# A change to a kernel

A Trainium2 kernel in raw Bass. Each change is traced through the code before it is run; then its result is given, and at the end why.

## The inputs

From the reference program:

~~~python
D_MODEL = 1024
BATCH = 1
SEQ = 256
DEPTH = 1
RWKV_WIDTH = D_MODEL // 2
RWKV_HEAD = 64
RWKV_HEADS = RWKV_WIDTH // RWKV_HEAD
DECAY_RANK = 64
AAA_RANK = 64
GATE_RANK = 128
RWKV_SPLITS = (RWKV_WIDTH, 2 * RWKV_WIDTH, 3 * RWKV_WIDTH,
               3 * RWKV_WIDTH + DECAY_RANK, 3 * RWKV_WIDTH + DECAY_RANK + AAA_RANK)
N_RWKV_COLS = 3 * RWKV_WIDTH + DECAY_RANK + AAA_RANK + GATE_RANK
LNX_EPS = 64e-5
S5_WIDTH = D_MODEL // 2
S5_GROUP = 16
S5_GROUPS = S5_WIDTH // S5_GROUP
S5_STATE = 64
STEP_MIN = 1e-3
STEP_MAX = 1e-1
N_IN_COLS = N_RWKV_COLS + S5_WIDTH + 2 * D_MODEL
D_FF = 256 * ((8 * D_MODEL // 3 + 255) // 256)
CONV_WIDTH = 3
NORM_EPS = 1e-6
DEPTH_2 = 2
CTX_LEN = 256
GRID_W = 64
GLA_HEADS = 4
GLA_KEY = D_MODEL // 2
GLA_VAL = D_MODEL
GLA_DK = GLA_KEY // GLA_HEADS
GLA_DV = GLA_VAL // GLA_HEADS
GLA_GATE_RANK = 16
GLA_TAU = 16.0
GLA_CHUNK = 64
MLA_HEADS = D_MODEL // 128
MLA_Q_RANK = 3 * D_MODEL // 8
MLA_KV_RANK = D_MODEL // 4
MLA_NOPE = 128
def setup_inputs(seed=0):
    out = dict(first_inputs(seed))
    for name, value in second_inputs(seed + 1).items():
        if name != "x":
            out[name + "_2"] = value
    return out
def setup_inputs(seed=0):
    import zlib
    import numpy as np
    out = dict(_drawn_inputs(seed))
    spreads = {}
    factors = {'b_gate': 8.0,
     'rwkv_w2': 8.0,
     'rwkv_lnx_b': 4.528,
     's5_a_re': 8.0,
     's5_b_glu': 8.0,
     'ffn_conv_b': 3.477,
     'ctx_2': 8.0,
     'c_ctx_2': 8.0,
     'b_ada_2': 6.305,
     'b_in_2': 8.0,
     'gla_wa_f_2': 8.0,
     'gla_ba_f_2': 44.443,
     'gla_wa_b_2': 8.0,
     'gla_ba_b_2': 33.67,
     'gla_norm_g_2': 8.0,
     'mla_q_norm_2': 8.0,
     'mla_kv_norm_2': 8.0,
     'mla_wuq_2': 8.0,
     'mla_wukv_2': 6.327,
     'mla_wo_2': 6.447,
     'conv_dw_2': 2.856,
     'conv_db_2': 8.0,
     'conv_ln_g_2': 35.404,
     'conv_ln_b_2': 64.0,
     'ffn_db_2': 8.0}
    for name, (base, spread) in spreads.items():
        noise = np.random.default_rng([zlib.crc32(name.encode()), seed]).standard_normal(out[name].shape)
        drawn = base * np.exp(spread * noise) if base else spread * noise
        out[name] = __import__('jax').numpy.asarray(drawn.astype(out[name].dtype))
    for name, factor in factors.items():
        out[name] = (out[name] * factor).astype(out[name].dtype)
    return out
~~~

## The kernel

This version passes the check below. Parts that the changes do not touch are left out, as marked.

~~~python
from contextlib import ExitStack
import numpy as np
import concourse.bass as bass
from concourse import mybir
P = 128
F32 = mybir.dt.float32
U32 = mybir.dt.uint32
ALU = mybir.AluOpType
ACT = mybir.ActivationFunctionType
AX_X = mybir.AxisListType.X
D = 1024
DT = D // P
# ... lines 13 to 27 left out
GH, GDK, GDV = 4, 128, 256
LEVELS = 7
# ... lines 30 to 61 left out
def shape_tables():
# ... lines 63 to 75 left out
    for back in (0, 1):
# ... lines 77 to 80 left out
        for lev in range(LEVELS):
            m = 64 >> lev
            own = (r // (2 * m) == c // (2 * m)) & ((r % (2 * m) >= m) == bool(back))
            asks = (i % (2 * m) >= m) != bool(back)
# ... lines 85 to 97 left out
GLA_COLS = 2 * P
HALF = P // 2
TWO_MASK = 2 * GLA_COLS
TWO_ROPE = TWO_MASK + 2 * LEVELS * HALF
TWO_TURN = TWO_ROPE + 2 * TX
TWO_COLS = TWO_TURN + 2 * P
# ... lines 104 to 143 left out
class Steps:
    def __init__(self, sem, table):
        self.sem, self.table, self.n = sem, table, 0
    def step(self, name=None):
        self.n += 1
        if name is not None:
            self.table[name] = (self.sem, self.n)
        return 1
def build(nc, t_in, out, known):
    table, stream, slab_last, job_of = {}, [], {}, {}
    ctx = ExitStack()
    with ctx:
# ... lines 156 to 158 left out
        sem = lambda n: ctx.enter_context(nc.semaphore(n))
        vector_steps, scalar_steps, pool_steps = sem("vector_steps"), sem("scalar_steps"), sem("pool_steps")
# ... lines 161 to 195 left out
        T, A, V, G = (Steps(x, table) for x in "TAVG")
# ... lines 197 to 200 left out
        def at(step):
            return step_of(step)[1]
# ... lines 203 to 251 left out
        ph = alloc(9, 2, S5_TILES)
# ... lines 253 to 275 left out
        two = alloc(TWO_COLS)
# ... lines 277 to 283 left out
        att = v_bias.rearrange("p (d h c) -> p d h c", d=2, h=GH)
        e_top = top[0]
        E = alloc(GH, 9, P)
        QK = alloc(GH, LEVELS, P)
# ... lines 288 to 292 left out
        O = alloc(8, 512)
# ... lines 294 to 345 left out
        def open_job(key, hold=False):
            while jobs[0] % BANKS in held:
                jobs[0] += 1
            b = jobs[0] % BANKS
            jobs[0] += 1
            if hold:
                held.add(b)
            if b in bank_job:
                pe.wait_ge(*step_of(("free", bank_job[b])))
            bank_job[b] = key
            job_of[key] = b
            return ps[:, b, :]
        open_slabs = []
        def close_job(key):
            for s in open_slabs:
                slab_last[s] = ("job", key)
            open_slabs.clear()
            return T.step(("job", key))
# ... lines 364 to 408 left out
                        ins.then_inc(tensor_jobs, T.step(("job", key)) if j < len(jobs_) - 1 else close_job(key))
        def bank(key):
            return ps[:, job_of[key], :]
# ... lines 412 to 426 left out
            act.wait_ge(tensor_jobs, at(("job", (tag, "ms"))))
# ... lines 428 to 460 left out
        def a_proj1(which, js):
            for j in js:
                dst = Ubr[:, 2 * j:2 * j + 2, :] if which == "u" else pj[:, 2 * j:2 * j + 2, 1:TX + 1]
                act.wait_ge(tensor_jobs, at(("job", (which, j))))
                act.copy(dst, bank((which, j)).rearrange("p (a b) -> p a b", b=TX)).then_inc(scalar_steps, A.step(("free", (which, j))))
        def a_gate1(j):
            act.wait_ge(tensor_jobs, at(("job", ("g", j))))
# ... lines 468 to 478 left out
        def a_prep():
# ... lines 480 to 484 left out
                    act.wait_ge(tensor_jobs, at(("job", (n, j))))
# ... lines 486 to 488 left out
            for j in range(2):
                act.wait_ge(tensor_jobs, at(("job", ("zg", j))))
                act.copy(r4["gg"][:, 2 * j:2 * j + 2, :], bank(("zg", j)).rearrange("p (a b) -> p a b", b=TX)).then_inc(scalar_steps, A.step(("free", ("zg", j))))
# ... lines 492 to 502 left out
            act.wait_ge(tensor_jobs, at(("job", ("ss", 1))))
# ... lines 504 to 555 left out
                ve.wait_ge(tensor_jobs, at(("job", ("ss", j))))
# ... lines 557 to 585 left out
                ve.wait_ge(tensor_jobs, at(("job", ("bo", j))))
# ... lines 587 to 589 left out
        HALVES = (slice(0, 64), slice(64, 128))
# ... lines 591 to 603 left out
        def a_tr():
            for n in ("v", "At", "Bt", "Kt"):
                for tt in range(2):
                    act.wait_ge(tensor_jobs, at(("job", ("tr", n, tt))))
                    act.copy(tm[n][:, tt, :], bank(("tr", n, tt))).then_inc(scalar_steps, A.step(("free", ("tr", n, tt))))
# ... lines 609 to 617 left out
        def t_gram():
            for n, lh, rh in GRAM:
                o = [open_job(("gr", n, e)) for e in range(2)]
                for u in range(8):
                    tt, m = u // 4, u % 4
                    for e, q in ((0, 0), (1, 1), (0, 1), (1, 0)):
                        rows, toks = HALVES[e], slice(tt * P + q * 64, tt * P + q * 64 + 64)
# ... lines 625 to 634 left out
                    ve.wait_ge(tensor_jobs, at(("job", ("gr", n, e))))
# ... lines 636 to 666 left out
        def a_chain(s, e):
            res, lh, rh, who = CHAIN[s]
            act.wait_ge(tensor_jobs, at(("job", ("ch", s, e))))
            act.copy(flat(mats(e, res)), bank(("ch", s, e))).then_inc(scalar_steps, A.step(("free", ("ch", s, e))))
# ... lines 671 to 673 left out
            ve.wait_ge(tensor_jobs, at(("job", ("ch", s, e))))
# ... lines 675 to 677 left out
                ve.tensor_tensor(flat(mats(e, res)), flat(mats(e, res)), o, ALU.add).then_inc(vector_steps, V.step(("free", ("ch", s, e))))
# ... lines 679 to 710 left out
        def a_apply():
            for e in range(2):
                act.wait_ge(tensor_jobs, at(("job", ("w", e))))
                act.copy(flat(mats(e, "W")), bank(("w", e))).then_inc(scalar_steps, A.step(("free", ("w", e))))
# ... lines 715 to 717 left out
                act.wait_ge(tensor_jobs, at(("job", ("tat", q))))
# ... lines 719 to 723 left out
                act.wait_ge(tensor_jobs, at(("job", ("u0", e))))
# ... lines 725 to 730 left out
        def t_serial():
            pe.wait_ge(scalar_steps, at(("free", ("u0", 1))))
            for c in range(4):
                tt, rows = c // 2, HALVES[c % 2]
                if c:
                    pe.wait_ge(vector_steps, at(("ST", c)))
                    o = open_job(("us", c))
                    for m in range(RT):
                        ins = pe.matmul(o[rows, m * P:(m + 1) * P], TAT[:, m, c * 64:(c + 1) * 64], ST[:, c, m, :], start=True, stop=True)
                    ins.then_inc(tensor_jobs, close_job(("us", c)))
                if c < 3:
                    o = open_job(("su", c))
                    for m in range(RT):
                        pe.matmul(o[:, m * P:(m + 1) * P], tm["Kt"][rows, tt, m * P:(m + 1) * P], tm["v"][rows, tt, m * P:(m + 1) * P],
# ... lines 745 to 747 left out
                    for m in range(RT):
                        ins = pe.matmul(o[:, m * P:(m + 1) * P], tm["Bt"][rows, tt, m * P:(m + 1) * P], solved(c)[:, m * P:(m + 1) * P],
# ... lines 750 to 758 left out
                for m in range(RT):
                    u = 4 * tt + m
                    for e, out_ in enumerate(HALVES):
                        y_ = o[out_, m * 64:(m + 1) * 64]
                        pe.matmul(y_, tm["v"][rows, tt, hcols(2 * m + e)], mats(e, "rk")[rows, u, :], start=(c == 0 and m == 0), stop=False,
                                  skip_group_check=True)
                    for e, out_ in enumerate(HALVES):
                        y_ = o[out_, m * 64:(m + 1) * 64]
                        ins = pe.matmul(y_, solved(c)[:, hcols(2 * m + e)], mats(e, "rb")[rows, u, :], start=False, stop=True,
                                        skip_group_check=True)
                ins.then_inc(tensor_jobs, close_job(("y", c)))
        def v_serial():
            ve.wait_ge(scalar_steps, at(("free", ("u0", 1))))
            for c in range(4):
                tt, rows = c // 2, HALVES[c % 2]
# ... lines 774 to 776 left out
                if c:
                    ve.wait_ge(tensor_jobs, at(("job", ("us", c))))
                    ve.tensor_tensor(solved(c), bank(("us", c))[rows, :], tm["U0"][rows, tt, :], ALU.add).then_inc(vector_steps, V.step(("free", ("us", c))))
                    table[("U", c)] = table[("free", ("us", c))]
                if c < 3:
                    ve.wait_ge(tensor_jobs, at(("job", ("su", c))))
                    ve.wait_ge(vector_steps, V.n)
                    if c == 0:
                        ve.tensor_tensor(flat(ST[:, 1]), bank(("su", c)), flat(PM), ALU.mult).then_inc(vector_steps, V.step(("free", ("su", c))))
                        table[("ST", 1)] = table[("free", ("su", c))]
# ... lines 787 to 791 left out
        def a_y():
            for c in range(4):
                act.wait_ge(tensor_jobs, at(("job", ("y", c))))
                act.copy(yR[:, :, c * 64:(c + 1) * 64], bank(("y", c))[:, 0:TX].rearrange("p (a b) -> p a b", b=64)).then_inc(scalar_steps, A.step(("free", ("y", c))))
# ... lines 796 to 799 left out
                act.wait_ge(tensor_jobs, at(("job", ("yv", j))))
# ... lines 801 to 815 left out
        def v_y():
            for j in range(2):
                ve.wait_ge(tensor_jobs, at(("job", ("ym", j))))
                ve.scalar_tensor_tensor(out=flat(yC)[:, j * 512:(j + 1) * 512], in0=bank(("ym", j)), scalar=-1.0 / 64,
                                                in1=flat(yR)[:, j * 512:(j + 1) * 512], op0=ALU.mult, op1=ALU.add).then_inc(vector_steps, V.step(("free", ("ym", j))))
            table["yc"] = table[("free", ("ym", 1))]
# ... lines 822 to 838 left out
        def v_s5a():
# ... lines 840 to 896 left out
            fb = lambda n: s[n].unsqueeze(2).to_broadcast([P, S5_TILES, 32])
# ... lines 898 to 909 left out
            for k in range(8):
                d = 1 << k
                ve.wait_ge(vector_steps, V.n)
                ck = ph[:, k, 0, :].unsqueeze(2).to_broadcast([P, S5_TILES, d])
                sk = ph[:, k, 1, :].unsqueeze(2).to_broadcast([P, S5_TILES, d])
# ... lines 915 to 954 left out
        def a_s5bt():
            for g in range(2):
                act.wait_ge(tensor_jobs, at(("job", ("bt", g))))
                act.copy(flat(bbt[:, g]), bank(("bt", g))).then_inc(scalar_steps, A.step(("free", ("bt", g))))
        def turns(s):
            return rot[:, 0, s:s + 1, :].to_broadcast([P, 2, TX]), rot[:, 1, s:s + 1, :].to_broadcast([P, 2, TX])
        def v_s5scan(s):
            cos, sin = turns(s)
            bu = bank(("bu", s)).rearrange("p (a b) -> p a b", b=TX)
            ve.wait_ge(tensor_jobs, at(("job", ("bu", s))))
# ... lines 965 to 967 left out
            ve.tensor_tensor(fwd2, bu, sin, ALU.mult).then_inc(vector_steps, V.step(("free", ("bu", s))))
# ... lines 969 to 972 left out
            rho = sp_["rho"][:, s:s + 1].to_broadcast([P, TX])
# ... lines 974 to 977 left out
                ve.wait_ge(tensor_jobs, at(("job", ("ys", s // 4 - 1))))
# ... lines 979 to 992 left out
            ve.wait_ge(tensor_jobs, at(("job", ("ys", m))))
# ... lines 994 to 1002 left out
        def a_s5c():
# ... lines 1004 to 1006 left out
                act.wait_ge(tensor_jobs, at(("job", ("gl", j))))
# ... lines 1008 to 1011 left out
            table["sgl"] = table[("free", ("gl", 1))]
# ... lines 1013 to 1038 left out
                ve.wait_ge(tensor_jobs, at(("job", ("bs", j))))
# ... lines 1040 to 1044 left out
                ve.wait_ge(tensor_jobs, at(("job", ("br", j))))
# ... lines 1046 to 1049 left out
        def a_mixed(job, tag, j):
            act.wait_ge(tensor_jobs, at(("job", (job, j))))
            act.copy(mixed[:, 2 * j:2 * j + 2, :], bank((job, j)).rearrange("p (a b) -> p a b", b=TX)).then_inc(scalar_steps, A.step(("free", (job, j))))
            act.wait_ge(scalar_steps, A.n)
            act.activation(tmp8[:, 2 * j:2 * j + 2, :], mixed[:, 2 * j:2 * j + 2, :], ACT.Square).then_inc(scalar_steps, A.step((tag, "sq", 2 * j)))
            table[(tag, "sq", 2 * j + 1)] = table[(tag, "sq", 2 * j)]
# ... lines 1056 to 1074 left out
        def a_ffn1():
            for m in range(FT):
                e = m % 2
                act.wait_ge(tensor_jobs, at(("job", ("up", m))))
# ... lines 1079 to 1084 left out
                act.copy(zf[e][:, :, 2:TX + 2], o).then_inc(scalar_steps, A.step())
# ... lines 1086 to 1092 left out
            act.wait_ge(tensor_jobs, at(("job", ("n3", "ms"))))
# ... lines 1094 to 1116 left out
        def v_mul1(m):
# ... lines 1118 to 1120 left out
            table[("cv", m)] = table[("u1", m)]
# ... lines 1122 to 1145 left out
        def a_ada(l):
            act.wait_ge(tensor_jobs, at(("job", ("ada_group", l, ADA - 1))))
            act.copy(mrow, bank(("ada", l))).then_inc(scalar_steps, A.step(("free", ("ada", l))))
        def v_ada_tr(l):
            ve.wait_ge(tensor_jobs, at(("job", ("adt", l))))
            for i in range(4):
                m_ = mod[:, l].rearrange("p (j i) c -> p j i c", i=4)[:, :, i, :]
                b = pc(("b_ada", l), 0, 48).rearrange("p (j i) -> p j i", i=4)[:, :, i:i + 1].to_broadcast([P, ADA, 2])
# ... lines 1154 to 1186 left out
                            ins.then_inc(tensor_jobs, T.step(("job", ("v", l, hf, tt))) if tt < 3 else close_job(("v", l, hf, tt)))
        def a_gla_in(l, n):
            for m in range(4):
                act.wait_ge(tensor_jobs, at(("job", ("k", l, m))))
# ... lines 1191 to 1193 left out
            act.wait_ge(tensor_jobs, at(("job", ("lr", l))))
# ... lines 1195 to 1198 left out
                ve.wait_ge(tensor_jobs, at(("job", ("q", l, m))))
# ... lines 1200 to 1205 left out
                    ve.wait_ge(tensor_jobs, at(("job", ("v", l, hf, tt))))
# ... lines 1207 to 1210 left out
        def units(l):
            for ph, tiles in phases(l):
                for i in range(2):
                    for d in range(2):
                        tt = tiles[i] if d == 0 else tiles[1 - i]
                        yield ph, i, d, tt
        def t_gate2(l, ph):
# ... lines 1218 to 1220 left out
            for d in range(2):
                for i, tt in enumerate(tiles):
# ... lines 1223 to 1228 left out
        def a_gate2(l, ph, between=None):
# ... lines 1230 to 1234 left out
            for n, (d, i) in enumerate(js):
                act.wait_ge(tensor_jobs, at(("job", ("gz", l, ph, d, i))))
# ... lines 1237 to 1248 left out
        def mrows(d):
            return two[:, d * GLA_COLS:(d + 1) * GLA_COLS]
        def needs(l, ph, i):
            return not (l == 1 and ph == "c"), not (ph == "x" and i == 1)
        def halves(a, lev, half):
            m = 64 >> lev
            return a.rearrange("p h (a e b) -> p h a e b", e=2, b=m)[:, :, :, half, :]
        def t_gla_D(l, u, ph, i, d, tt):
            need_o, need_s = needs(l, ph, i)
            if i == 0:
                pe.wait_ge(vector_steps, at(("gl", l, ph)))
                pe.wait_ge(*step_of("loaded_two%d" % l))
            gi = tt % 2
            for w in range(2 if need_s else 1):
                o = open_job(("D", l, u, "cs"[w]))
                for hd in range(GH):
# ... lines 1265 to 1291 stand in the diff
                for hd in range(GH):
                    ins = pe.transpose(o[:, hd * P:(hd + 1) * P], ke[:, hd, :], C["ident"])
                ins.then_inc(tensor_jobs, close_job(("kt", l, u)))
        def t_gla_S(l, u, ph, i, d, tt):
            if needs(l, ph, i)[1]:
                pe.wait_ge(scalar_steps, at(("free", ("kt", l, u))))
                for w in range(2):
                    o = open_job(("S", l, u, w))
                    for x in range(2):
                        hd = 2 * w + x
                        ins = pe.matmul(o[:, x * GDV:(x + 1) * GDV], kem[:, hd, :], vt[:, tt, hd * GDV:(hd + 1) * GDV],
                                           start=True, stop=True)
                    ins.then_inc(tensor_jobs, close_job(("S", l, u, w)))
        def t_gla_O(l, u, ph, i, d, tt):
# ... lines 1306 to 1311 stand in the diff
                    for x in range(4):
                        hd, et = 2 * w + x // 2, x % 2
                        pe.matmul(o[:, x * P:(x + 1) * P], vt[:, tt, hd * GDV + et * P:hd * GDV + (et + 1) * P], att[:, d, hd, :],
                                     start=True, stop=False)
                        ins = pe.matmul(o[:, x * P:(x + 1) * P], S[:, d, hd, et * P:(et + 1) * P], qe[:, hd, :],
                                           start=False, stop=True)
                    ins.then_inc(tensor_jobs, close_job(("O", l, u, w)))
        def t_gla(l):
            us = list(units(l))
            t_gla_D(l, 0, *us[0])
            t_fill(l, "start")
            for u in range(8):
                if u < 7:
                    t_gla_D(l, u + 1, *us[u + 1])
                if u == 2:
                    t_gate2(l, "x")
                t_gla_att(l, u, *us[u])
                t_fill(l, u)
                t_gla_S(l, u, *us[u])
                t_gla_O(l, u, *us[u])
# ... lines 1332 to 1342 left out
        def a_gla_cum(l, u, ph, i, d, tt):
            need_o, need_s = needs(l, ph, i)
# ... lines 1345 to 1347 left out
            act.wait_ge(tensor_jobs, at(("job", ("D", l, u, "c"))))
            if need_o:
                if u > 0 and needs(l, *list(units(l))[u - 1][0:2])[0]:
                    act.wait_ge(vector_steps, at(("diff", l, u - 1, LEVELS - 1)))
                act.copy(cumS, o).then_inc(scalar_steps, A.step(("cum", l, u)))
# ... lines 1353 to 1356 left out
                act.wait_ge(tensor_jobs, at(("job", ("D", l, u, "s"))))
                act.activation(E[:, :, 8, :], bank(("D", l, u, "s")).rearrange("p (a b) -> p a b", b=P), ACT.Exp,
                               scale=-1.0 / 16).then_inc(scalar_steps, A.step(("free", ("D", l, u, "s"))))
            table[("Ecs", l, u)] = ("A", A.n)
        def a_gla_E(l, u, ph, i, d, tt):
            if needs(l, ph, i)[0]:
                for lev in range(LEVELS):
                    act.wait_ge(vector_steps, at(("diff", l, u, lev)))
                    for half in range(2):
                        e_ = halves(E[:, :, lev, :], lev, half)
                        act.activation(e_, e_, ACT.Exp, scale=(-1.0 if half != d else 1.0) / 16).then_inc(scalar_steps, A.step(("E", l, u, lev)))
        def a_gla_kt(l, u, ph, i, d, tt):
            if needs(l, ph, i)[1]:
                act.wait_ge(tensor_jobs, at(("job", ("kt", l, u))))
                act.copy(flat(kem), bank(("kt", l, u))).then_inc(scalar_steps, A.step(("free", ("kt", l, u))))
        def a_gla(l):
            us = list(units(l))
            a_gla_cum(l, 0, *us[0])
            a_gla_E(l, 0, *us[0])
            a_fill(l, "start")
# ... lines 1377 to 1382 stand in the diff
                    a_gate2(l, "x", between=lambda: a_gla_kt(l, u, *us[u]))
                else:
                    a_gla_kt(l, u, *us[u])
                if u < 7:
                    a_gla_E(l, u + 1, *us[u + 1])
                a_fill(l, u)
        def v_gla_diff(l, u, ph, i, d, tt):
            if needs(l, ph, i)[0]:
                ve.wait_ge(scalar_steps, at(("cum", l, u)))
                ve.wait_ge(vector_steps, V.n)
                if u > 0 and needs(l, *list(units(l))[u - 1][0:2])[0]:
                    ve.wait_ge(pool_steps, at(("Kp", l, u - 1, LEVELS - 1)))
                for lev in range(LEVELS):
                    m = 64 >> lev
                    c_ = cumS.rearrange("p h (a b) -> p h a b", b=2 * m)
                    e_ = E[:, :, lev, :].rearrange("p h (a b) -> p h a b", b=2 * m)
                    edge = c_[:, :, :, m - 1 + d:m + d].to_broadcast([P, GH, HALF // m, 2 * m])
                    ve.tensor_tensor(e_, c_, edge, ALU.subtract).then_inc(vector_steps, V.step(("diff", l, u, lev)))
        def v_gla_keys(l, u, ph, i, d, tt):
            if needs(l, ph, i)[1]:
# ... lines 1403 to 1406 left out
                    ve.wait_ge(tensor_jobs, at(("job", ("kt", l, u - 1))))
                ve.tensor_tensor(ke, kT[:, :, tt * P:(tt + 1) * P], E[:, :, 8, :], ALU.mult).then_inc(vector_steps, V.step(("ke", l, u)))
                col = 127 if d == 0 else 0
                ve.tensor_copy(tile_decay[:, u % 2, :], E[:, :, 7, col]).then_inc(vector_steps, V.step(("E_read", l, u)))
        def v_gla_prod(l, u, ph, i, d, tt):
            if needs(l, ph, i)[0]:
                tok = slice(tt * P, (tt + 1) * P)
                ve.wait_ge(scalar_steps, at(("free", ("k", l, 3))))
                ve.wait_ge(vector_steps, at(("free", ("q", l, 3))))
                for lev in range(LEVELS):
                    ve.wait_ge(scalar_steps, at(("E", l, u, lev)))
                    ve.tensor_tensor(halves(QK[:, :, lev, :], lev, 1 - d), halves(qT[:, :, tok], lev, 1 - d), halves(E[:, :, lev, :], lev, 1 - d),
                                     ALU.mult).then_inc(vector_steps, V.step(("QK", l, u, lev)))
        def p_gla_prod(l, u, ph, i, d, tt):
            if needs(l, ph, i)[0]:
# ... lines 1422 to 1428 stand in the diff
                                     ALU.mult).then_inc(pool_steps, G.step(("Kp", l, u, lev)))
        def v_gla_qe(l, u, ph, i, d, tt):
            if needs(l, ph, i)[0]:
# ... lines 1432 to 1454 stand in the diff
                    ve.wait_ge(tensor_jobs, at(("job", ("O", l, u, w))))
                    dst = O[:, 4 * w:4 * w + 4, tt * P:(tt + 1) * P]
                    src = bank(("O", l, u, w)).rearrange("p (a b) -> p a b", b=P)
                    if i == 0:
                        ve.tensor_copy(dst, src).then_inc(vector_steps, V.step(("free", ("O", l, u, w))))
                    else:
                        ve.tensor_tensor(dst, dst, src, ALU.add).then_inc(vector_steps, V.step(("free", ("O", l, u, w))))
        def v_gla_S(l, u, ph, i, d, tt):
            if needs(l, ph, i)[1]:
                ve.wait_ge(vector_steps, V.n)
                for w in range(2):
                    ve.wait_ge(tensor_jobs, at(("job", ("S", l, u, w))))
                    for x in range(2):
# ... lines 1468 to 1471 left out
                table[("S", l, d) + nxt] = table[("free", ("S", l, u, 1))]
        def v_gla(l):
            us = list(units(l))
            ve.memset(S.rearrange("p a b c -> p (a b c)"), 0.0).then_inc(vector_steps, V.step(("S", l, 0, "c", 0)))
            table[("S", l, 1, "c", 0)] = table[("S", l, 0, "c", 0)]
            ve.wait_ge(vector_steps, V.n)
            ve.memset(att.rearrange("p d h c -> p (d h c)"), 0.0).then_inc(vector_steps, V.step())
            v_gla_diff(l, 0, *us[0])
            v_gla_keys(l, 0, *us[0])
            v_gla_qe(l, 0, *us[0])
            v_gla_prod(l, 0, *us[0])
            for u in range(8):
                if u < 7:
                    v_gla_diff(l, u + 1, *us[u + 1])
                if u == 2:
                    v_gate2(l, "x")
                v_gla_att(l, u, *us[u])
                if u < 7:
                    v_gla_keys(l, u + 1, *us[u + 1])
                    v_gla_prod(l, u + 1, *us[u + 1])
                v_gla_O(l, u, *us[u])
                v_gla_S(l, u, *us[u])
                if u < 7:
                    v_gla_qe(l, u + 1, *us[u + 1])
            ve.wait_ge(vector_steps, V.n)
            table[("gla_unit", l, 7)] = ("V", V.n)
        def a_gla_out(l, n):
            for hd in range(GH):
                act.wait_ge(vector_steps, at(("gla_unit", l, 7)))
                act.activation(sqO[:, 2 * hd:2 * hd + 2, 0:n], O[:, 2 * hd:2 * hd + 2, 0:n], ACT.Square).then_inc(scalar_steps, A.step(("osq", l, hd)))
            both_tables()
            for hd in range(GH):
                act.wait_ge(tensor_jobs, at(("job", ("on", l, hd))))
# ... lines 1505 to 1510 left out
            act.wait_ge(tensor_jobs, at(("job", ("r", l, m))))
# ... lines 1512 to 1514 left out
        def t_gla_out(l, n):
            t_gate(l, n, 0, 0)
            for hd in range(GH):
# ... lines 1518 to 1520 left out
        def v_gla_out(l, n):
            for m in range(8):
                ve.wait_ge(scalar_steps, at(("osq", l, m // 2)))
                ve.wait_ge(scalar_steps, at(("free", ("r", l, m))))
                ve.scalar_tensor_tensor(out=O[:, m, 0:n], in0=O[:, m, 0:n], scalar=pc(("gla_norm_g", l), m),
# ... lines 1526 to 1528 left out
            for m in range(8):
                ve.tensor_tensor(O[:, m, 0:n], O[:, m, 0:n], rsO[:, m // 2, 0:n], ALU.mult).then_inc(vector_steps, V.step(("yo", l, m)))
# ... lines 1531 to 1538 left out
            act.wait_ge(tensor_jobs, at(("job", ("gt", l, b, m))))
# ... lines 1540 to 1550 left out
                ve.wait_ge(tensor_jobs, at(("job", ("br2", l, b, m))))
# ... lines 1552 to 1561 left out
        def t_mla_in(l, n):
# ... lines 1563 to 1567 left out
            turn = two[:, TWO_TURN:TWO_TURN + P]
# ... lines 1569 to 1578 left out
        def t_turn(key, ready, src):
            pe.wait_ge(scalar_steps, at(ready))
            o = open_job(key)
            pe.matmul(o[:, 0:TX], two[:, TWO_TURN + P:TWO_TURN + 2 * P], src[:, 0:TX], start=True, stop=True).then_inc(tensor_jobs, close_job(key))
        def a_mla_in(l, n):
            act.wait_ge(vector_steps, at(("free", ("br2", l, 0, DT - 1))))
            for m in range(3):
                act.wait_ge(tensor_jobs, at(("job", ("cq", l, m))))
                act.activation(cq[:, m, 0:n], bank(("cq", l, m))[:, 0:n], ACT.Identity, bias=pc(("b_in", l, "cq"), m)).then_inc(scalar_steps, A.step(("free", ("cq", l, m))))
            for m in range(2):
                act.wait_ge(tensor_jobs, at(("job", ("ckv", l, m))))
                act.activation(ckv[:, m, :], bank(("ckv", l, m)), ACT.Identity, bias=pc(("b_in", l, "ckv"), m)).then_inc(scalar_steps, A.step(("free", ("ckv", l, m))))
            act.wait_ge(tensor_jobs, at(("job", ("kr", l))))
            act.copy(krT, bank(("kr", l))).then_inc(scalar_steps, A.step(("free", ("kr", l))))
# ... lines 1593 to 1596 left out
            act.wait_ge(tensor_jobs, at(("job", ("cqn", l))))
# ... lines 1598 to 1603 left out
            act.wait_ge(tensor_jobs, at(("job", ("ckvn", l))))
# ... lines 1605 to 1610 left out
        def rope(x, turned, key, name=None):
            cos, sin = two[:, TWO_ROPE:TWO_ROPE + TX], two[:, TWO_ROPE + TX:TWO_ROPE + 2 * TX]
            ve.wait_ge(tensor_jobs, at(("job", key)))
            ve.tensor_tensor(turned, bank(key)[:, 0:TX], sin, ALU.mult).then_inc(vector_steps, V.step(("free", key)))
# ... lines 1615 to 1659 left out
        def a_mla_qn(l, n, hd):
            if hd >= 2:
                act.wait_ge(tensor_jobs, at(("job", ("sc", l, hd - 2, n // P - 1))))
            act.wait_ge(tensor_jobs, at(("job", ("qn", l, hd))))
            act.copy(qn[hd % 2][:, 0:n], bank(("qn", l, hd))[:, 0:n]).then_inc(scalar_steps, A.step(("free", ("qn", l, hd))))
        def a_mla_kn(l, n, hd):
            act.wait_ge(tensor_jobs, at(("job", ("kn", l, hd))))
            act.copy(kn[hd % 2], bank(("kn", l, hd))).then_inc(scalar_steps, A.step(("free", ("kn", l, hd))))
        def a_mla_vh(l, n, hd):
            if hd >= 2:
                act.wait_ge(tensor_jobs, at(("job", ("mo", l, hd - 2))))
            act.wait_ge(tensor_jobs, at(("job", ("vh", l, hd))))
            act.copy(flat(vh[hd % 2]), bank(("vh", l, hd))).then_inc(scalar_steps, A.step(("free", ("vh", l, hd))))
        def a_mla_qr(l, n, hd):
            if hd % 2 == 0:
                if hd >= 4:
                    act.wait_ge(tensor_jobs, at(("job", ("sc", l, hd - 3, n // P - 1))))
                act.wait_ge(tensor_jobs, at(("job", ("qr", l, hd))))
                act.copy(qr[(hd // 2) % 2][:, 0:n], bank(("qr", l, hd))[:, 0:n]).then_inc(scalar_steps, A.step(("free", ("qr", l, hd))))
# ... lines 1679 to 1699 left out
            ve.wait_ge(tensor_jobs, at(("job", ("sc", l, hd, qt))))
# ... lines 1701 to 1706 left out
        def a_mla_exp(l, n, hd, qt, k0):
# ... lines 1708 to 1711 left out
                act.wait_ge(tensor_jobs, at(("job", ("pt", l) + prev)))
            act.activation(pr[s][:, k0:512], bank(("sc", l, hd, qt))[:, k0:512], ACT.Exp, bias=smx[:, s, 1:2], scale=MLA_SCALE,
                                  accum_out=smx[:, s, 2:3]).then_inc(scalar_steps, A.step(("ex", l, hd, qt)))
            table[("free", ("sc", l, hd, qt))] = table[("ex", l, hd, qt)]
# ... lines 1716 to 1729 left out
                ve.wait_ge(tensor_jobs, at(("job", ("mo", l, hd - 2))))
            ve.wait_ge(tensor_jobs, at(("job", ("pt", l, hd, qt))))
# ... lines 1732 to 1742 left out
        def a_mla_o(l, n, hd):
            act.wait_ge(tensor_jobs, at(("job", ("mo", l, hd))))
            act.copy(mO[:, hd, 0:n], bank(("mo", l, hd))[:, 0:n]).then_inc(scalar_steps, A.step(("free", ("mo", l, hd))))
# ... lines 1746 to 1756 left out
        def t_mla(l, n):
# ... lines 1758 to 1761 left out
            last = n // P - 1
# ... lines 1763 to 1822 left out
            act.wait_ge(tensor_jobs, at(("job", ("cg", l, m))))
# ... lines 1824 to 1826 left out
        def v_glu(l, n, m):
            ve.wait_ge(pool_steps, at(("hc0", l, m)))
            ve.wait_ge(tensor_jobs, at(("job", ("ca", l, m))))
# ... lines 1830 to 1835 left out
        def p_pads(l):
            po.wait_ge(vector_steps, at(("gla_unit", l, 7)))
            for m in range(DT):
                if m == CSLOT0 - 2:
                    po.wait_ge(vector_steps, at(("free", ("br2", l, 0, DT - 1))))
                po.memset(conv_slot[m + 2], 0.0).then_inc(pool_steps, G.step(("hc0", l, m)))
# ... lines 1842 to 1876 left out
                act.wait_ge(tensor_jobs, at(("job", ("gt", l, 2, m))))
# ... lines 1878 to 1900 left out
        def v_ln_sqsum(tag, n, k):
# ... lines 1902 to 1904 left out
            table[(tag, "sqsum")] = table[(tag, "sqread", k)]
        def a_ln_rs(tag, n):
            both_tables()
            act.wait_ge(tensor_jobs, at(("job", (tag, "var"))))
# ... lines 1909 to 1911 left out
        def v_ln(tag, buf, n):
            ve.wait_ge(vector_steps, V.n)
            ve.wait_ge(tensor_jobs, at(("job", (tag, "mean"))))
# ... lines 1915 to 1919 left out
            table[("free", (tag, "mean"))] = table[(tag, "cen", DT - 1)]
# ... lines 1921 to 1941 left out
                tensor_jobs, T.step(("job", (tag, "delta"))))
# ... lines 1943 to 1945 left out
        def a_ln_close(tag, n, nxt):
# ... lines 1947 to 1950 left out
            act.wait_ge(tensor_jobs, at(("job", (tag, "delta"))))
# ... lines 1952 to 1959 left out
            for k in range(DT):
                act.wait_ge(vector_steps, at((tag, "nrm", k)))
                for c in range(n // TX):
                    cols = slice(c * TX, (c + 1) * TX)
                    act.activation(H[:, k, cols], X[:, k, cols], ACT.Identity, bias=a[:, DT + k, c:c + 1],
                                   scale=a[:, k, c:c + 1]).then_inc(scalar_steps, A.step(("H", *nxt, k)))
        def v_coef(l, part, gain, beta):
            a = coef[:, 2 * l + part]
            up = mod[:, l, (3 * part + 1) * DT:(3 * part + 2) * DT, :]
            by = lambda key: pc(key, 0, DT).unsqueeze(2).to_broadcast([P, DT, 2])
# ... lines 1970 to 1991 left out
            ve.wait_ge(tensor_jobs, at(("job", (tag, "pivot"))))
# ... lines 1993 to 2009 left out
            ve.wait_ge(tensor_jobs, at(("job", (tag, "delta"))))
            ve.wait_ge(scalar_steps, at((tag, "delta2")))
            off_mean(0)
            ve.wait_ge(tensor_jobs, at(("job", (tag, "var"))))
# ... lines 2014 to 2043 left out
            ve.wait_ge(tensor_jobs, at(("job", (jobname, l, m))))
# ... lines 2045 to 2068 left out
        def a_ffn2(l, n):
            c = n // TX
            for m in range(FT):
# ... lines 2072 to 2075 left out
                for g in range(2):
                    key = ("fu", l, m) if n == TX else ("fu", l, m, g)
                    act.wait_ge(tensor_jobs, at(("job", key)))
                    o = bank(key)[:, g * TX:(g + 1) * TX] if n == TX else bank(key)
                    o = o.rearrange("p (a b) -> p a b", b=TX)
                    act.copy(z2[e][:, g, 0:c, 1:TX + 1], o).then_inc(scalar_steps, A.step())
# ... lines 2082 to 2279 left out
        def _(gpsimd):
            nonlocal po
            po = gpsimd
            po.wait_ge(loaded["par"], at("loaded_par"))
            po.dma_start(flat(cond), t_in["cond"]).then_inc(loaded["cond"], 16)
            po.dma_start(flat_of(s5b), t_in["s5b"]).then_inc(loaded["s5"], 16)
            po.dma_start(flat_of(s5c), t_in["s5c"]).then_inc(loaded["s5"], 16)
            po.wait_ge(vector_steps, at(("free", ("ys", 3))))
            po.dma_start(rows1, t_in["rows1"]).then_inc(loaded["rows1"], 16)
            po.wait_ge(vector_steps, at("rwkv_done"))
            po.dma_start(X[:, :, TX:512], t_in["ctx"]).then_inc(loaded["ctx"], 16)
            po.wait_ge(vector_steps, at(("b2_free", 0)))
            for l in range(LAYERS):
                if l:
                    po.wait_ge(vector_steps, at(("b2_free", l)))
                po.dma_start(rowsl, t_in["rowsl"][l]).then_inc(loaded["rowsl%d" % l], 16)
                po.dma_start(v_bias, t_in["v_bias"][l]).then_inc(loaded["rowsl%d" % l], 16)
                po.dma_start(two, t_in["two"]).then_inc(loaded["two%d" % l], 16)
# ... lines 2298 to 2316 left out
def _layout(inputs, stream):
# ... lines 2318 to 2325 left out
    one, two = shape_tables()
# ... lines 2327 to 2377 left out
def make(new, known, n_slabs):
    nc = new()
    shapes = dict(_SHAPES, w=(n_slabs, P, SLAB, P))
    t_in = {n: nc.dram_tensor(f"in_{n}", s, F32, kind="ExternalInput").ap() for n, s in shapes.items()}
    out = nc.dram_tensor("out_xt", (P, DT, TX), F32, kind="ExternalOutput").ap()
    stream, table = build(nc, t_in, out, known)
    return nc, stream, table
def kernel(**inputs):
# ... lines 2386 to 2388 left out
    _, stream, table = make(new, {}, 1024)
# ... lines 2390 to 2392 left out
    got = r.results[0]["out_xt"]
    return np.ascontiguousarray(got.transpose(2, 1, 0).reshape(1, TX, D))
~~~

## The check

Each version is built for the chip and then run in the instruction-level simulator with its race detector on. The run must end, and the outputs must be finite and agree with the reference within bounds. A version can fail by a data race, a semaphore race, a deadlock, NaN or inf, wrong values, a read of memory that it has not written, or a refusal by the build. The simulator fills memory that was never written with NaN and refuses most reads of bytes that still belong to an earlier tile. The race detector takes semaphore waits and drains, with what follows from them, as order. Queue order serves between TensorE's matmuls and transposes, except in the row-tile case below; on another engine it does not order a compute instruction's write after an earlier compute instruction's read, whatever the distance. It also counts as data races, when nothing orders them, two engines on one PSUM bank and 32-partition quadrant, reads included; two matmuls from different row tiles of one tiling mode into one bank and quadrant; and two Pool instructions in which different Q7 cores both read or both write the same 16 partitions, the cores being counted from each operand's start partition. A wait on an engine's compute instruction covers its earlier compute instructions. Most reads of SBUF or PSUM bytes last written under another tensor's name are refused, padding included.

## Change 1, to the kernel above

~~~diff
--- before.py
+++ after.py
@@ -1265,27 +1265,34 @@
                     ins = pe.matmul(o[:, hd * P:(hd + 1) * P], gl[:, d, gi, hd * P:(hd + 1) * P],
                                        mrows(d)[:, w * P:(w + 1) * P], start=True, stop=True)
                 ins.then_inc(tensor_jobs, close_job(("D", l, u, "cs"[w])))
+        LEVEL_BANK = [(0,), (1, 2, 3, 4), (5, 6)]
+        def level_col(lev):
+            return 128 * ((lev - 1) % 4)
         def t_gla_att(l, u, ph, i, d, tt):
             need_o, need_s = needs(l, ph, i)
             if need_o:
-                for j in range((LEVELS + 1) // 2):
-                    levs = range(2 * j, min(2 * j + 2, LEVELS))
-                    pe.wait_ge(vector_steps, at(("QK", l, u, levs[-1])))
-                    pe.wait_ge(pool_steps, at(("Kp", l, u, levs[-1])))
-                    o = open_job(("at", l, u, j))
-                    for lev in levs:
-                        m = 64 >> lev
-                        for hd in range(GH):
-                            x = (lev % 2) * GH + hd
-                            asks = QK[:, hd, lev, :].rearrange("p (a e b) -> p a e b", e=2, b=m)[:, :, 1 - d, :]
-                            ins = pe.matmul(o[:, x * HALF:(x + 1) * HALF].rearrange("p (a b) -> p a b", b=m), QK[:, hd, lev, :], asks,
-                                               start=True, stop=True)
-                    ins.then_inc(tensor_jobs, close_job(("at", l, u, j)))
                 o = open_job(("at", l, u, "d"))
                 for hd in range(GH):
                     ins = pe.matmul(o[:, hd * P:(hd + 1) * P], kT[:, hd, tt * P:(tt + 1) * P], qT[:, hd, tt * P:(tt + 1) * P],
                                        start=True, stop=True)
                 ins.then_inc(tensor_jobs, close_job(("at", l, u, "d")))
+                for j in range(3):
+                    o = open_job(("at", l, u, j))
+                    for lev in LEVEL_BANK[j]:
+                        pe.wait_ge(vector_steps, at(("QK", l, u, lev)))
+                        pe.wait_ge(pool_steps, at(("Kp", l, u, lev)))
+                        for hd in range(GH):
+                            if lev == 0:
+                                ins = pe.matmul(o[64 * d:64 * d + 64, hd * HALF:(hd + 1) * HALF], QK[:, hd, 0, 64 * d:64 * d + 64],
+                                                QK[:, hd, 0, 64 * (1 - d):64 * (1 - d) + 64], start=True, stop=True)
+                                continue
+                            for w in range(2):
+                                toks = slice(64 * w, 64 * w + 64)
+                                x = level_col(lev) + 32 * hd
+                                asks = QK[:, hd, lev, toks].rearrange("p (a e b) -> p a e b", e=2, b=64 >> lev)[:, :, 1 - d, :]
+                                ins = pe.matmul(o[toks, x:x + 32].rearrange("p (a b) -> p a b", b=64 >> lev), QK[:, hd, lev, toks], asks,
+                                                start=True, stop=True)
+                    ins.then_inc(tensor_jobs, close_job(("at", l, u, j)))
             if need_s:
                 pe.wait_ge(vector_steps, at(("ke", l, u)))
                 o = open_job(("kt", l, u))
@@ -1306,6 +1313,7 @@
             if needs(l, ph, i)[0]:
                 pe.wait_ge(vector_steps, at(("qe", l, u)))
                 pe.wait_ge(vector_steps, at(("att", l, u)))
+                pe.wait_ge(scalar_steps, at(("free", ("at", l, u, 0))))
                 pe.wait_ge(vector_steps, at(("S", l, d, ph, i)))
                 for w in range(2):
                     o = open_job(("O", l, u, w))
@@ -1377,6 +1385,7 @@
             for u in range(8):
                 if u < 7:
                     a_gla_cum(l, u + 1, *us[u + 1])
+                a_gla_first(l, u, *us[u])
                 if u == 2 and l == 0:
                     a_gate2(l, "x")
                 if u == 2 and l == 1:
@@ -1422,7 +1431,7 @@
                 tok = slice(tt * P, (tt + 1) * P)
                 po.wait_ge(scalar_steps, at(("free", ("k", l, 3))))
                 if u > 0 and needs(l, *list(units(l))[u - 1][0:2])[0]:
-                    po.wait_ge(tensor_jobs, at(("job", ("at", l, u - 1, 3))))
+                    po.wait_ge(tensor_jobs, at(("job", ("at", l, u - 1, 2))))
                 for lev in range(LEVELS):
                     po.wait_ge(scalar_steps, at(("E", l, u, lev)))
                     po.tensor_tensor(halves(QK[:, :, lev, :], lev, d), halves(kT[:, :, tok], lev, d), halves(E[:, :, lev, :], lev, d),
@@ -1432,23 +1441,37 @@
                 ve.wait_ge(scalar_steps, at(("free", ("D", l, u, "c"))))
                 ve.tensor_tensor(qe, qT[:, :, tt * P:(tt + 1) * P], E[:, :, 7, :], ALU.mult).then_inc(vector_steps, V.step(("qe", l, u)))
                 table[("E_read", l, u)] = table[("qe", l, u)]
+        def a_gla_first(l, u, ph, i, d, tt):
+            if needs(l, ph, i)[0]:
+                rows = slice(64 * d, 64 * d + 64)
+                act.wait_ge(vector_steps, at(("free", ("at", l, u, "d"))))
+                act.wait_ge(tensor_jobs, at(("job", ("at", l, u, 0))))
+                act.copy(att[rows, d, :, 64 * (1 - d):64 * (1 - d) + 64],
+                         bank(("at", l, u, 0))[rows, 0:4 * HALF].rearrange("p (h c) -> p h c", h=GH)).then_inc(scalar_steps, A.step(("free", ("at", l, u, 0))))
         def v_gla_att(l, u, ph, i, d, tt):
             if needs(l, ph, i)[0]:
-                for lev in range(LEVELS):
-                    m = 64 >> lev
-                    ve.wait_ge(tensor_jobs, at(("job", ("at", l, u, lev // 2))))
-                    x = TWO_MASK + (d * LEVELS + lev) * HALF
-                    mk = two[:, x:x + HALF].bitcast(U32).rearrange("p (a b) -> p a b", b=m).unsqueeze(1).to_broadcast([P, GH, HALF // m, m])
-                    x = (lev % 2) * GH * HALF
-                    got = bank(("at", l, u, lev // 2))[:, x:x + GH * HALF].rearrange("p (h a b) -> p h a b", h=GH, b=m)
-                    last = lev % 2 or lev == LEVELS - 1
-                    ve.wait_ge(vector_steps, V.n)
-                    ve.copy_predicated(halves(att[:, d], lev, 1 - d), mk, got).then_inc(vector_steps, V.step(("free", ("at", l, u, lev // 2)) if last else None))
+                before = [v for v, x in enumerate(units(l)) if v < u and x[2] == d and needs(l, *x[0:2])[0]]
+                if before:
+                    ve.wait_ge(scalar_steps, at(("free", ("at", l, before[-1], 0))))
+                    ve.wait_ge(tensor_jobs, at(("job", ("O", l, before[-1], 1))))
                 ve.wait_ge(tensor_jobs, at(("job", ("at", l, u, "d"))))
                 ve.wait_ge(vector_steps, V.n)
                 ve.copy_predicated(att[:, d], bc4(C["ident"].bitcast(U32)), bank(("at", l, u, "d")).rearrange("p (h c) -> p h c", h=GH)).then_inc(
                     vector_steps, V.step(("free", ("at", l, u, "d"))))
-                table[("att", l, u)] = table[("free", ("at", l, u, "d"))]
+                for lev in range(1, LEVELS):
+                    m = 64 >> lev
+                    j = 1 if lev < 5 else 2
+                    ve.wait_ge(tensor_jobs, at(("job", ("at", l, u, j))))
+                    ve.wait_ge(vector_steps, V.n)
+                    x = level_col(lev)
+                    for w in range(2):
+                        rows = slice(64 * w, 64 * w + 64)
+                        c = TWO_MASK + (d * LEVELS + lev) * HALF + 32 * w
+                        mk = two[rows, c:c + 32].bitcast(U32).rearrange("p (a b) -> p a b", b=m).unsqueeze(1).to_broadcast([64, GH, 32 // m, m])
+                        got = bank(("at", l, u, j))[rows, x:x + 128].rearrange("p (h a b) -> p h a b", h=GH, b=m)
+                        ve.copy_predicated(halves(att[rows, d, :, rows], lev, 1 - d), mk, got).then_inc(
+                            vector_steps, V.step(("free", ("at", l, u, j)) if w and lev in (4, LEVELS - 1) else None))
+                table[("att", l, u)] = table[("free", ("at", l, u, 2))]
         def v_gla_O(l, u, ph, i, d, tt):
             if needs(l, ph, i)[0]:
                 for w in range(2):
~~~

### Trace

1. The hunks, in order.
   - `t_gla_att`: the jobs go from 0..3 plus "d" to "d", 0, 1, 2. Level 0 becomes one 64-row block, and levels 1..6 become two 64-row blocks at `level_col(lev) + 32 * hd`.
   - `t_gla_O`: adds a scalar wait on `("free", ("at", l, u, 0))`.
   - `a_gla`: inserts `a_gla_first(l, u, *us[u])` between `a_gla_cum(u + 1)` and the `a_gate2` calls.
   - `p_gla_prod`: the wait on `("at", l, u - 1, 3)` becomes job 2.
   - `a_gla_first`: new ScalarE copy of the level 0 block from PSUM into `att`.
   - `v_gla_att`: waits on earlier use, then the diagonal, then levels 1..6 in two row halves each.

2. Shapes of levels 1..6. For `lev` = 1, b = 32, so a 64-token slice gives a = 1 and 32 asking columns. For `lev` = 3, b = 8, a = 4; for `lev` = 6, b = 1, a = 32. The output is always 32 columns. `level_col` gives 0, 128, 256, 384 for levels 1..4 and 0, 128 for 5 and 6; adding 32 * 3 + 32 ends job 1 at column 512, exactly one bank, and job 2 at 256. The reads `x:x + 128` match the written columns on both row halves.

3. Level 0. Pool writes keys into half `d` and VectorE writes queries into half `1 - d`. The matmul takes lhsT tokens `64 * d` (keys) and moving tokens `64 * (1 - d)` (queries), with output rows `64 * d` and columns 0..256. ScalarE reads exactly those rows and columns and puts them at `att[rows, d, :, 64 * (1 - d)...]`. With m = 64 the `own` mask covers that whole block, so dropping the mask loses nothing.

4. Masks. For `lev` >= 1 a block of 2m <= 64 tokens lies inside one 64-token half, so the dropped cross-half products were masked out anyway. The mask columns `32 * w .. 32 * w + 32` are the asking columns of half `w`. `mk`, `got` and the output are all [64, 4, 32 // m, m], and the operands start on the same partition. Values agree with the old layout.

5. Do the half-row matmuls conflict in one bank? All contract 128 partitions, so no two are on different row tiles; rows 0..63 and 64..127 are column tiles, which may share a bank. `start=True` clears bits over the bank, yet nothing here accumulates, so data already written stays. No fault here.

6. Ordering of `att`. The diagonal write waits for the previous level 0 copy of the same `d` and for `("O", l, before[-1], 1)`, the last reader. ScalarE waits on the diagonal step, so its overwrite of `att[rows, d]` follows both. VectorE's later levels write `att[rows, d, :, rows]`, the diagonal 64-blocks, while ScalarE writes an off-diagonal one: disjoint bytes. `t_gla_O` waits on `att` and on the ScalarE step. These accesses are ordered.

7. Bank release. Job 0 is freed by the ScalarE step, jobs 1 and 2 at `w` = 1 of levels 4 and 6, and "d" by its own step. Every key that `open_job` may look up is recorded. Pool's new wait names the last job of the previous unit, which covers jobs "d", 0 and 1 too.

8. Can the queues block each other? First trip, u = 0. ScalarE runs `a_gla_cum(1)`, then `a_gla_first(0)`. VectorE runs `v_gla_diff(1)`, which needs `("cum", l, 1)` (already issued ahead) and Kp of unit 0, then `v_gla_att(0)`, whose diagonal needs only the "d" job. PE's "d" job comes after D(1), and its job 0 needs QK and Kp of level 0, which come from E of unit 0. ScalarE gets its two steps and continues to kt(0) and E(1). Trip u = 1 has the same shape.

9. Trip u = 2 differs, because each engine has gate work for phase "x". The issue orders are:
   - ScalarE: `a_gla_cum(3)`, `a_gla_first(2)`, `a_gate2(l, "x")`.
   - VectorE: `v_gla_diff(3)`, `v_gate2(l, "x")`, `v_gla_att(2)`.
   - PE: D(3), `t_gate2(l, "x")`, att(2).

   `a_gla_first(2)` begins with `act.wait_ge(vector_steps, at(("free", ("at", l, u, "d"))))`. That step is issued in `v_gla_att(2)`, behind `v_gate2(l, "x")`. So the question is whether `v_gate2` needs anything from `a_gate2`, which now sits behind `a_gla_first(2)`.

10. The body of `v_gate2` is left out, so the dependency is taken from the printed lines around it. The gate products are jobs `("gz", l, ph, d, i)`, and the printed consumer is ScalarE: `act.wait_ge(tensor_jobs, at(("job", ("gz", l, ph, d, i))))`. The result, `gl`, is awaited by PE as `pe.wait_ge(vector_steps, at(("gl", l, ph)))`, a VectorE step. The value therefore appears to go PE to ScalarE to VectorE, so `v_gate2` has to wait for a ScalarE step of `a_gate2(l, "x")`.

11. Following that: at u = 2 VectorE stands in `v_gate2`, waiting for ScalarE's gate step. ScalarE stands in `a_gla_first(2)`, waiting for the vector count that `v_gla_att(2)` would post. A wait holds its engine's in-order stream, and the Trainium skill's overview gives each engine its own instruction stream with synchronisation only through semaphores, so nothing goes round either wait. PE can finish the gz jobs if banks allow, and that releases neither side.

12. Did the old code have this cycle? Before, ScalarE went from `a_gla_cum(3)` straight to `a_gate2`, with no dependence on VectorE's att of unit 2, and VectorE then passed `v_gate2`. The inserted call creates the cycle. For l == 1 the `between` lambda is inside `a_gate2`, also after `a_gla_first`, so the order is the same there; l == 0 is reached first.

13. Is unit 2 exempt through `needs`? For l = 0, `needs` gives need_o = True in every unit, so `a_gla_first(2)` does wait. Only l = 1 in phase "c" skips it.

14. Ranking: operands, masks, PSUM layout and `att` ordering hold. The cycle at l = 0, u = 2 is independent of timing, since it follows from the issue order of two queues. Its one unseen link is the ScalarE wait inside `v_gate2`, strongly implied by gz being read on ScalarE and `gl` being posted on VectorE. The forecast is that ScalarE and VectorE wait on each other for ever.

Verdict before the run: it deadlocks (chance of passing: 9 in 100).

### Result

The version deadlocked.

~~~text
DeadlockException: Deadlock detected!
simulate(): machine quiescent with 6 timeline(s) still parked — deadlock:
  Core 0: ACT waits for DVE, DVE waits for ACT.
  Core 0: ACT is stuck at I-9454 (EventSemaphore, just before kernel.py:1449): vector_steps (Sem100) is 662 and must be >= 664. DVE I-12236 (TensorTensor, kernel.py:1248) would add 1, but DVE is stuck at it; 1831 more instructions would add to it.
  Core 0: DVE is stuck at I-12236 (TensorTensor, kernel.py:1248): scalar_steps (Sem101) is 319 and must be >= 330. ACT I-9455 (TensorCopy, kernel.py:1449) would add 1, but comes 1 instruction after I-9454, where ACT is stuck; 789 more instructions would add to it.
  Core 0: SP is stuck at I-16400 (DMACopy, kernel.py:2333): tensor_jobs (Sem103) is 300 and must be >= 303. PE I-3179 (Matmult, kernel.py:1293) would add 1, but comes 17 instructions after I-3161, where PE is stuck; 816 more instructions would add to it.
  Core 0: PE is stuck at I-3161 (EventSemaphore, just before kernel.py:1293): scalar_steps (Sem101) is 319 and must be >= 322. ACT I-9455 (TensorCopy, kernel.py:1449) would add 1, but comes 1 instruction after I-9454, where ACT is stuck; 789 more instructions would add to it.
  Core 0: PL is stuck at I-15836 (EventSemaphore, just before kernel.py:1437): tensor_jobs (Sem103) is 300 and must be >= 301. PE I-3179 (Matmult, kernel.py:1293) would add 1, but comes 17 instructions after I-3161, where PE is stuck; 816 more instructions would add to it.
~~~

## Trying a fix

Steps 9 to 12 found it: at I-9454 ACT's `a_gla_first` needs vector_steps 664, DVE at line 1248 needs scalar_steps 330, likely inside `v_gate2`. ScalarE must issue `a_gate2` first, matching VectorE's and PE's order; only the inserted call has to move.

~~~diff
--- before.py
+++ after.py
@@ -1386,7 +1386,7 @@
                 if u < 7:
                     a_gla_cum(l, u + 1, *us[u + 1])
-                a_gla_first(l, u, *us[u])
                 if u == 2 and l == 0:
                     a_gate2(l, "x")
+                a_gla_first(l, u, *us[u])
                 if u == 2 and l == 1:
                     a_gate2(l, "x", between=lambda: a_gla_kt(l, u, *us[u]))
~~~

ScalarE can now finish the gate steps, release VectorE to post the diagonal, then copy level 0 before `kt`, which is PE's job order. In layer 1 unit 2 belongs to phase "c", where the copy is skipped, so `between` is unaffected. The remaining risk is a fault the deadlock hid, such as half-row PSUM operands or ordering of `att`; the printed waits and shapes appear sound. Chance of passing: 85 in 100.

The patched version passed the check.

The run confirms that the new issue order ends the deadlock and that the rest of change 1 passes; it was not run on a chip, and no hunk was tested alone. The patch cures the fault and adds no wait. That line 1248 is in `v_gate2` was a guess at left-out lines, marked likely. No other printed place needs mending.

## Why change 1 failed

Each engine runs its stream in order, so a wait may not stand ahead of a step which the awaited engine needs first. `a_gla` and `v_gla` set the two orders. Before the change ScalarE went from `a_gla_cum` straight to `a_gate2`, and needed nothing from `v_gla_att` of that unit.

A chip would likely hang too: the hang page of the Trainium skill lists an unsatisfiable set of semaphore waits as a cause.

The trace in hindsight. Steps 9 to 11 decided it. Step 10 rested on the left-out body of `v_gate2`; the message bears out a VectorE wait on ScalarE's count there, with DVE short by 11 scalar steps, though the line's place in `v_gate2` stays likely.

Step 7 has one false phrase: "the last job of the previous unit". Job 2 is the last attention job; where `needs` asks for them, the `kt`, `S` and `O` jobs are closed after it in the same unit. Its use as cover for the attention jobs holds.

Step 12's "so the order is the same there" is right about order, and step 13 supplies the exemption for phase "c" of `l = 1`. The patched version relies on it too, since for `l == 1` the call still stands before `a_gate2`.

The result also supports the value and ordering checks of steps 2 to 6, since the patched version passes with that code unchanged.

To carry over. When a wait on another engine is inserted into one engine's in-order stream, list what stands behind it on that engine, and check whether the other engine needs any of that, directly or through a third engine, before it posts the awaited step; trips with extra work, such as `u == 2` here, need their own check.
